# A change to a kernel

A Trainium2 kernel in raw Bass. Each change is traced through the code before it is run; then its result is given, and at the end why.

## The inputs

From the reference program:

~~~python
D_MODEL = 1024
BATCH = 1
SEQ = 1024
DEPTH = 1
DEC_BATCH = 8
DEC_SEQ = 8
PAST_LEN = 4096
PAGE_SIZE = 128
MLA_HEADS = 8
NOPE_DIM = 64
ROPE_DIM = 32
V_DIM = 64
Q_LORA = 384
KV_LORA = 256
MLA_WIDTH = MLA_HEADS * V_DIM
MLA_SCALE = (NOPE_DIM + ROPE_DIM) ** -0.5
ROPE_THETA = 10000.0
Q_BLOCK = 128
CONV_DIM = D_MODEL // 2
CONV_WIDTH = 3
MEM_LEN = 256
X_HEADS = 4
X_HEAD_DIM = 128
X_WIDTH = X_HEADS * X_HEAD_DIM
X_SCALE = X_HEAD_DIM ** -0.5
N_BRANCH = 3
NORM_EPS = 1e-6
DEEPNORM_ALPHA = (2 * DEPTH) ** 0.25
DEEPNORM_BETA = (8 * DEPTH) ** -0.25
NEG_INF = -1e30
SPLIT_SIZES = (Q_LORA, KV_LORA, ROPE_DIM, MLA_WIDTH,
               CONV_DIM, CONV_DIM, CONV_DIM, CONV_DIM,
               X_WIDTH, X_WIDTH, N_BRANCH * D_MODEL)
IN_COLS = int(sum(SPLIT_SIZES))
SPLIT_POINTS = tuple(int(v) for v in np.cumsum(SPLIT_SIZES)[:-1])
kernel_name = "hybrid_mla_shortconv_memxattn_step"
~~~

The reference program's inputs, by name, type and shape:

~~~text
x_prompt: float32 [1, 1024, 1024]
x_sample: float32 [8, 8, 1024]
mem_prompt: float32 [1, 256, 1024]
cache_ckv: float32 [1, 320, 128, 256]
cache_kr: float32 [1, 320, 128, 32]
cache_conv: float32 [1, 8, 2, 512]
cache_mem_k: float32 [1, 8, 256, 4, 128]
cache_mem_v: float32 [1, 8, 256, 4, 128]
page_table: int32 [8, 32]
w_in: float32 [1, 1024, 7328]
q_norm_g: float32 [1, 384]
kv_norm_g: float32 [1, 256]
w_uq: float32 [1, 384, 768]
w_uk: float32 [1, 256, 8, 64]
w_uv: float32 [1, 256, 8, 64]
conv_w: float32 [1, 3, 512]
w_mk: float32 [1, 1024, 512]
w_mv: float32 [1, 1024, 512]
w_p_mla: float32 [1, 512, 1024]
w_p_conv: float32 [1, 512, 1024]
w_p_x: float32 [1, 512, 1024]
w_o: float32 [1, 1024, 1024]
ln_g: float32 [1, 1024]
ln_b: float32 [1, 1024]
~~~

## The kernel

This version passes the check below. Parts that the changes do not touch are left out, as marked.

~~~python
from contextlib import ExitStack
import numpy as np
import concourse.bass as bass
from concourse import mybir
F32 = mybir.dt.float32
F32R = mybir.dt.float32r
I32 = mybir.dt.int32
ALU = mybir.AluOpType
ACT = mybir.ActivationFunctionType
AX = mybir.AxisListType.X
P = 128
BANK = 512
# ... lines 13 to 18 left out
T = SEQ + NS
# ... lines 20 to 23 left out
H, NOPE, ROPE, VD = 8, 64, 32, 64
QK = NOPE + ROPE
HALF = ROPE // 2
QL, KVL = 384, 256
QT, CT = QL // P, KVL // P
MLAW, CONVD, XH, XD = H * VD, D // 2, 4, 128
# ... lines 30 to 65 left out
def project_latents(nc, ps, a, k, at):
# ... lines 67 to 76 left out
    k["uq"], k["ukv"] = m("p2_uq", [P, QT, H * QK]), m("p2_kv", [P, 2, CT, H * VD])
# ... lines 78 to 86 left out
    assert w_at + 4 * (2 * QT * H * QK + 4 * CT * H * VD) <= w_at + 8 * KT * LAT
    m = Map(nc, w_at)
    k["uqh"], k["uql"] = m("p2_uqh", [P, QT, H * QK], F32R), m("p2_uql", [P, QT, H * QK], F32R)
    k["kvh"], k["kvl"] = m("p2_kvh", [P, 2, CT, H * VD], F32R), m("p2_kvl", [P, 2, CT, H * VD], F32R)
# ... lines 91 to 111 left out
    with ExitStack() as c:
# ... lines 113 to 202 left out
        def _(pe):
            def turn(i):
# ... lines 205 to 249 left out
            turn(0)
            turn(1)
            latents(0, [0])
            idle_products(1)
            for t in range(KT):
# ... lines 255 to 257 left out
                if t == 3 or t == 5:
                    turn(2 + (t - 3) // 2)
            for i in range(2, NT):
                latents(i, range(KT))
                if i + 2 < NT:
                    turn(i + 2)
# ... lines 264 to 466 left out
def make_qkv(nc, ps, a, k, at, block):
    uqh, uql, kvh, kvl, kr, tok = k["uqh"], k["uql"], k["kvh"], k["kvl"], k["kr"], k["tok"]
    assert at <= k["qkv_at"] - 4 * (2 * QT * H * QK + 4 * CT * H * VD)
    ch = Map(nc, at)("p2_ch", [P, 2, QT, P], F32R)
    m = Map(nc, k["qkv_low"])
    t1, t2 = m("p2_t1", [P, H, ROPE]), m("p2_t2", [P, H, ROPE])
# ... lines 473 to 484 left out
    with ExitStack() as c:
# ... lines 486 to 513 left out
        def _(pe):
            def turn(p):
# ... lines 516 to 573 left out
            turn(0)
            for p in range(LAST):
                turn(p + 1)
# ... lines 577 to 656 left out
        @block.vector
        def _(dve):
            def lo(p):
                r, s = rows(order[p]), p % 2
                dve.wait_ge(ch_done, p + 1)
                if p >= 2:
                    dve.wait_ge(q_done, p - 1)
                c0 = ps[:, 2 * s, 0:QT * P].rearrange("p (t w) -> p t w", w=P)
                c1 = ps[:, 2 * s + 1, 0:CT * P].rearrange("p (t w) -> p t w", w=P)
                low = cl[:, s, :, 0:r] if p else ch[:, s, :, NS:2 * NS]
                last = dve.tensor_tensor(low, c0[:, :, 0:r], f32(ch[:, s, :, 0:r]), ALU.subtract)
                if p:
                    tokens = slice((p - 1) * P, p * P)
                    last = dve.tensor_tensor(gl[:, :, tokens], c1, f32(gh[:, :, tokens]), ALU.subtract)
                last.then_inc(cl_done, 1)
            def rope(p):
                i = order[p]
                r = rows(i)
                if p == 0:
                    dve.wait_ge(q_low_kept, 1)
                    for half in range(2):
                        cols = slice(half * 4 * QK, (half + 1) * 4 * QK)
                        last = dve.scalar_tensor_tensor(out=k["q_s"][:, cols], in0=ps[0:NS, 6 + half, 0:4 * QK],
                                                        scalar=MLA_SCALE, in1=k["q_s"][:, cols], op0=ALU.mult, op1=ALU.add)
                    last.then_inc(q_kept, 1)
                dve.wait_ge(q_kept, p + 1)
                if p:
                    dve.wait_ge(q_rope, 2 * p)
                qr = (k["q"][:, i, :] if i < NPT else k["q_s"][:, :]).rearrange("p (h n) -> p h n", n=QK)[:, :, NOPE:QK]
                cos = k["cos"][0:r, i, :].unsqueeze(1).broadcast_to([r, H, ROPE])
                sin = k["sin"][0:r, i, :].unsqueeze(1).broadcast_to([r, H, ROPE])
                dve.tensor_tensor(t1[0:r], qr, cos, ALU.mult)
                dve.tensor_tensor(t2[0:r, :, 0:HALF], qr[:, :, HALF:ROPE], sin[:, :, 0:HALF], ALU.mult)
                dve.tensor_tensor(t2[0:r, :, HALF:ROPE], qr[:, :, 0:HALF], sin[:, :, HALF:ROPE], ALU.mult).then_inc(q_rope, 1)
                dve.wait_ge(q_rope, 2 * p + 1)
                dve.tensor_tensor(qr, t1[0:r], t2[0:r], ALU.add).then_inc(q_rope, 1)
            def head_low(n):
                dve.wait_ge(h_high, n + 1)
                src, high, low = head_ends(n)
                for to, of in zip(low, high):
                    last = dve.tensor_tensor(to, src, f32(of), ALU.subtract)
                last.then_inc(h_low, 1)
            def key_low(u):
                dve.wait_ge(first_high, u // 4 + 1)
                _, high, low = key_ends(k, u)
                dve.tensor_tensor(low, ps[0:NOPE, 6, :], f32(high), ALU.subtract).then_inc(first_low, 1)
            lo(0)
            for p in range(LAST):
                lo(p + 1)
                rope(p)
                if p == 4:
                    key_low(0)
            head_low(0)
            head_low(1)
            rope(LAST)
            key_low(4)
            head_low(2)
            head_low(3)
BLOCKS = [3, 0, 2, 1]
def prompt_attention(nc, ps, a, k, at, block):
    m = Map(nc, k["y_at"])
    k["w_mk"] = m("p4_w_mk", [P, KT, XW])
    k["mem"] = Map(nc, k["top"])("p4_mem", [P, MEM // P, D])
    m = Map(nc, at)
    qh, ql, kh, kl = k["split"]
    PR, PT, LAG = 8, 4, 3
    QB = 2 * P
    pr = m("p3_pr", [P, PR, SEQ])
    pt = m("p3_pt", [P, PT, BANK])
    low = m("p3_low", [VD, 2, QB])
    nmax, tot, rec = m("p3_nmax", [P, PR]), m("p3_tot", [P, PR]), m("p3_rec", [P, PR])
    assert m.at <= k["split_at"]
    blocks = [(h, j) for h in range(H) for j in BLOCKS]
    NB = len(blocks)
    units = [(h, 2 * j + e) for h, j in blocks for e in range(2)]
    NU = len(units)
    n_chunks = lambda n: units[n][1] // 4 + 1
    BANKS = (0, 2, 0, 1, 2, 0, 2, 3)
    bank_of = lambda n: BANKS[n % NPT]
    after = lambda n: n - (2, 2, 2, 3, 3, 2, 2, 3)[n % NPT]
# ... lines 737 to 743 stand in the diff
            return []
        return [[("chunk", g - g % 4 + b, m) for b, m in pair] for pair in PAIRS[g % 4]]
    def chunks(g):
        return [item for pair in pairs(g) for item in pair]
    by_pe = lambda g: [item for item in turns(g) if item[2] < 2]
    ring = []
    for g in range(NB + LAG):
        ring += chunks(g - LAG)[:2] + by_pe(g) + chunks(g - LAG)[2:]
    place = {r: p for p, r in enumerate(ring)}
    chunk_no = {r: c for c, r in enumerate([r for r in ring if r[0] == "chunk"])}
    turn_no = {r: c for c, r in enumerate([r for g in range(NB) for r in turns(g)])}
    block_end = [place[("chunk", g, j)] + 1 for g, (_, j) in enumerate(blocks)]
    def members(item):
        _, g, m = item
        h, j = blocks[g]
        both = [(2 * m, 0), (2 * m, 1), (2 * m + 1, 0), (2 * m + 1, 1)]
        return both if m < j else [both[0], both[1], both[3]]
    with ExitStack() as c:
        sem = lambda n: k["sem"]("p3_" + n)
        turned, hi_done, lo_done = sem("turned"), sem("hi_done"), sem("lo_done")
        pt_act, pt_dve = sem("pt_act"), sem("pt_dve")
        scored, masked, maxed, exped, recd, normed = (sem("scored"), sem("masked"), sem("maxed"), sem("exped"),
                                                      sem("recd"), sem("normed"))
        valued, low_done, y_done = sem("valued"), sem("low_done"), sem("y_done")
        mem_in, w_mk_in = sem("mem_in"), sem("w_mk_in")
        k_kept, v_kept = k["k_kept"], k["v_kept"]
        def wait_out(eng, item):
            if item[0] == "turn":
                eng.wait_ge(lo_done, turn_no[item] + 1)
            else:
                eng.wait_ge((pt_act, pt_dve)[chunk_no[item] % 2], chunk_no[item] // 2 + 1)
        def turn_ends(item):
            _, n, part = item
            cols = slice((part % 2) * BANK, (part % 2 + 1) * BANK)
            if part < 2:
                return ps[0:QK, 4 + place[item] % 2, :], qh[:, n % 2, cols], ql[:, n % 2, cols]
            raw = k["kT"][n % 2 * NOPE:(n % 2 + 1) * NOPE, n // 2, cols]
            return raw, kh[0:NOPE, n % 2, cols], kl[0:NOPE, n % 2, cols]
        def chunk_ends(item):
            w = len(members(item)) * P
            return ps[:, 4 + place[item] % 2, 0:w], pt[:, chunk_no[item] % PT, 0:w]
        @block.sync
        def _(sp):
            sp.wait_ge(k["qkv_turned"], NT)
            sp.dma_start(k["mem"][:, :, :], a["mem_prompt"][0].rearrange("(t p) d -> p t d", p=P)).then_inc(mem_in, 16)
            sp.dma_start(k["w_mk"][:, :, :], a["w_mk"][0].rearrange("(t p) n -> p t n", p=P)).then_inc(w_mk_in, 16)
            sp.wait_ge(mem_in, 16)
            sp.wait_ge(w_mk_in, 16)
        @block.tensor
        def _(pe):
            def turn(item):
                _, n, part = item
                p = place[item]
                if p >= 2:
                    wait_out(pe, ring[p - 2])
                for j in range(4):
                    i = (part % 2) * 4 + j
                    src = k["q"][:, i, n * QK:(n + 1) * QK]
                    last = pe.transpose(ps[0:QK, 4 + p % 2, j * P:(j + 1) * P], src, k["ident"][:, :])
                last.then_inc(turned, 1)
# ... lines 804 to 810 stand in the diff
                    last = pe.transpose(ps[:, 4 + p % 2, x * P:(x + 1) * P],
                                        pr[:, (2 * g + e) % PR, kt * P:(kt + 1) * P], k["ident"][:, :])
                last.then_inc(turned, 1)
            def scores(n):
                h, i = units[n]
                s, b = h % 2, bank_of(n)
                if h and n % NPT == 0:
                    pe.wait_ge(lo_done, 4 * h - 1)
                elif h and n % NPT == 2:
                    pe.wait_ge(lo_done, 4 * h)
                if n >= 2:
                    pe.wait_ge(exped, after(n) + 1)
                elif n == 0:
                    pe.wait_ge(k["h_low"], len(HEAD_PARTS))
                    pe.wait_ge(k["first_low"], 2)
                q = slice(i * P, (i + 1) * P)
                for ck in range(i // 4 + 1):
                    k0, kn = ck * BANK, min(BANK, (i + 1) * P - ck * BANK)
                    for j, (x, w) in enumerate(((qh, kh), (qh, kl), (ql, kh))):
                        last = pe.matmul(ps[:, b + ck, 0:kn], x[:, s, q], w[:, s, k0:k0 + kn],
                                         start=(j == 0), stop=(j == 2))
                last.then_inc(scored, 1)
            def values(item):
                _, g, m = item
                h, j = blocks[g]
                c = chunk_no[item]
                wait_out(pe, item)
                if c == 0:
                    pe.wait_ge(k_kept, H)
                    pe.wait_ge(v_kept, NPT)
                if m == 0 and g >= 2:
                    pe.wait_ge(y_done, g - 1)
                on = dict(start=(m == 0), stop=(m == j))
                pe.matmul(ps[0:VD, 6 + g % 2, 0:QB], k["v"][:, 2 * m, h, :], pt[:, c % PT, 0:QB], **on)
                q0 = 0 if m < j else P
                last = pe.matmul(ps[VD:2 * VD, 6 + g % 2, q0:QB], k["v"][:, 2 * m + 1, h, :],
                                 pt[:, c % PT, QB:2 * QB - q0], **on)
                last.then_inc(valued, 1)
            behind = []
            for g in range(NB + LAG):
                if g < NB:
                    scores(2 * g)
                if not pairs(g - LAG):
                    scores(2 * g + 1)
                    for item in by_pe(g):
                        turn(item)
                if g == 0:
                    pe.wait_ge(k_kept, 6)
                    keys_product(pe, ps, k, 6)
                elif g == 1:
                    pe.wait_ge(v_kept, NPT)
                    keys_product(pe, ps, k, 7)
                for x, pair in enumerate(pairs(g - LAG)):
                    for item in pair:
                        turn_probs(item)
                    if x == 0 and g < NB:
                        scores(2 * g + 1)
                    if x == 0:
                        for item in by_pe(g):
                            turn(item)
                    for item in behind:
                        values(item)
                    behind = pair
            for item in behind:
                values(item)
        @block.scalar
        def _(act):
            def high(item):
                if item[2] < 2:
                    act.wait_ge(turned, place[item] + 1)
                else:
                    act.wait_ge(k_kept, H // 2 + item[1] // 2 + 1)
                if item[1] >= 2:
                    act.wait_ge(scored, (item[1] - 1) * NPT)
                src, hi, _ = turn_ends(item)
                nc.scalar.activation(hi, src, ACT.Copy).then_inc(hi_done, 1)
            def keep(item):
                c = chunk_no[item]
                act.wait_ge(turned, place[item] + 1)
                if c >= PT:
# ... lines 891 to 908 left out
            for g in range(NB + LAG + 1):
                mine = [item for item in chunks(g - LAG) if chunk_no[item] % 2 == 0]
                if 1 <= g <= NB and g != 2:
# ... lines 912 to 916 left out
                if g < NB:
# ... lines 918 to 927 left out
        def _(dve):
# ... lines 929 to 964 left out
            for g in range(NB + LAG + 1):
                mine = [item for item in chunks(g - LAG) if chunk_no[item] % 2 == 1]
                if 1 <= g <= NB:
                    recip(2 * g - 2)
                if g < NB:
# ... lines 970 to 972 left out
                if 1 <= g <= NB:
                    recip(2 * g - 1)
                if g < NB:
# ... lines 976 to 995 left out
def decode_space(nc, k, at):
    e = {}
    m = Map(nc, at)
    e["qlat"], e["qrope"] = m("p5_qlat", [P, CT, DECB, H * DECS]), m("p5_qrope", [P, DECB, H * DECS])
    e["mask"] = m("p5_mask", [H * DECS, DECB, NS])
# ... lines 1001 to 1004 left out
    e["end"] = k["top"] + 4 * QT * H * QK - 4 * ROWK * NAT * KVL
# ... lines 1006 to 1010 left out
    e["q_rows"] = Map(nc, k["q_rows_at"])("p5_q_rows", [P, 2, KVL // 32, H * DECS])
# ... lines 1012 to 1022 left out
    h, part = n // 2, slice(n % 2 * 4, n % 2 * 4 + 4)
# ... lines 1024 to 1050 left out
def cross_prompt(nc, ps, a, k, at, e, clear_old, block):
# ... lines 1052 to 1060 left out
    wukT, qsT = m("p5_wukT", [NOPE, H, KVL]), m("p5_qsT", [NOPE, H, NS])
# ... lines 1062 to 1066 left out
    assert m.at <= TOP - 4 * 2 * CT * H * VD
# ... lines 1068 to 1071 left out
    with ExitStack() as c:
# ... lines 1073 to 1109 left out
        def _(pe):
# ... lines 1111 to 1129 left out
            for h in range(H):
# ... lines 1131 to 1133 left out
            for t in range(CT):
                for j in range(H // 2):
# ... lines 1136 to 1362 left out
def decode_attention(nc, ps, a, k, at, e, late, clear_old, block):
    R = H * DECS
    HK = BANK // 2
    NB = KVL // 32
# ... lines 1367 to 1370 left out
    m = Map(nc, at + 8 * S * P * (NB + 1))
# ... lines 1372 to 1379 left out
    oT = m("p5_oT", [P, CT, H, NS])
# ... lines 1381 to 1388 left out
    with ExitStack() as c:
# ... lines 1390 to 1427 left out
        def _(pe):
# ... lines 1429 to 1446 left out
            def scores(n, part):
# ... lines 1448 to 1464 left out
                if NB - 1 not in part:
# ... lines 1466 to 1512 left out
            for n in range(0, NG, S):
# ... lines 1514 to 1518 left out
                if p == 0:
                    scores(n, range(NB))
                    turn_side(0)
                    turn_probs(0)
                elif p > 0 and p % G == 0:
                    scores(n, range(NB // 2))
                    turn_side(p // G)
                    turn_probs(p)
                    scores(n, range(NB // 2, NB))
                else:
                    scores(n, range(NB))
# ... lines 1530 to 1547 left out
            for h in range(H):
# ... lines 1549 to 1552 left out
        def out_cols(b):
            src = ps[:, SIDE, R:(1 + CT) * R].rearrange("p (t h w) -> p t h w", h=H, w=DECS)
# ... lines 1555 to 1847 left out
def cross_decode(nc, ps, a, k, at, e, block):
# ... lines 1849 to 1869 left out
    with ExitStack() as c:
# ... lines 1871 to 1899 left out
        def _(pe):
            def turn(b):
# ... lines 1902 to 1950 left out
            for r in range(DECB + 3):
                in_step(((r, turn), (r - 1, scores), (r - 2, turn_probs), (r - 3, values), (r - 4, turn_out)))
# ... lines 1953 to 2032 left out
def merge(nc, ps, a, k, e, block):
# ... lines 2034 to 2048 left out
    ring = slabs("p7_ring", ring_at, [P, T])
# ... lines 2050 to 2093 left out
    with ExitStack() as c:
# ... lines 2095 to 2143 left out
        def _(sp):
# ... lines 2145 to 2156 left out
            def load_gate(p):
# ... lines 2158 to 2162 left out
                if bi < 2:
# ... lines 2164 to 2167 left out
                    sp.dma_start(ring[p % 4][:, :], k["g_kept"][BRANCHES[bi], d]).then_inc(ring_in[p % 4], 16)
# ... lines 2169 to 2439 left out
        def _(dve):
# ... lines 2441 to 2573 left out
            for p in range(NJ):
                bi, d = divmod(p, KT)
                for n, (t0, tn) in enumerate(PIECES):
# ... lines 2577 to 2582 left out
                    else:
                        dve.wait_ge(ring_in[p % 4], 16 * (p // 4 + 1))
                        gate = ring[p % 4][:, t0:t0 + tn]
# ... lines 2586 to 2653 left out
def hybrid_step(nc, a):
    with ExitStack() as c:
# ... lines 2656 to 2672 left out
        k["q_kept"] = nc.dram_tensor("q_kept", [DECB, 32, KVL // 32, H * DECS], F32).ap()
        small = keep.at
        k |= {"ssq": keep("ssq", [P, NT, 2]), "q_s": keep("q_s", [NS, H * QK]), "qx_s": keep("qx_s", [P, XH, NS])}
# ... lines 2676 to 2678 left out
        k["y_x"], k["y_mla"] = keep("y_x", [P, XH, T]), keep("y_mla", [P, H // 2, T])
# ... lines 2680 to 2682 left out
        k["top"] = TOP - 4 * (QT * H * QK + 2 * CT * H * VD)
# ... lines 2684 to 2692 left out
        k["q"] = attn("q", [P, NPT, H * QK])
        k["kT"] = attn("kT", [P, H // 2, SEQ])
        k["gh"] = attn("gh", [P, CT, SEQ], F32R)
        k["v"] = attn("v", [P, NPT, H, VD])
# ... lines 2697 to 2704 left out
        before = len(sems)
# ... lines 2706 to 2715 left out
def tables():
# ... lines 2717 to 2726 left out
    new = np.full((H, DECS, DECB, DECB, DECS), NEG)
# ... lines 2728 to 2730 left out
    new = new.reshape(H * DECS, DECB, NS)
# ... lines 2732 to 2755 left out
~~~

## The check

Each version is built for the chip and then run in the instruction-level simulator with its race detector on. The run must end, and the outputs must be finite and agree with the reference within bounds. A version can fail by a data race, a semaphore race, a deadlock, NaN or inf, wrong values, a read of memory that it has not written, or a refusal by the build. The simulator fills memory that was never written with NaN and refuses most reads of bytes that still belong to an earlier tile.

## Change 1, to the kernel above

~~~diff
--- before.py
+++ after.py
@@ -737,7 +737,8 @@
     assert all(n_chunks(n) == 1 for n in range(NU) if n % NPT in (2, 3, 6, 7))
     def turns(g):
         h = g // 4 + 1
-        return [("turn", h, part) for part in ((1,), (2, 3), (0,), ())[g % 4]] if g < NB and h < H else []
+        parts = ((1,), (2, 3), (0,), ()) if g >= 4 else ((), (), (1, 2), (3, 0))
+        return [("turn", h, part) for part in parts[g % 4]] if g < NB and h < H else []
     PAIRS = [[((0, 0), (0, 1)), ((0, 2), (0, 3))], [((1, 0), (2, 0))], [((2, 1), (2, 2))], [((3, 0), (3, 1))]]
     def pairs(g):
         if not 0 <= g < NB:
@@ -804,7 +805,8 @@
             def turn_probs(item):
                 _, g, m = item
                 p = place[item]
-                wait_out(pe, ring[p - 2])
+                if p >= 2:
+                    wait_out(pe, ring[p - 2])
                 if m == 0:
                     pe.wait_ge(normed, 2 * g + 2)
                 for x, (kt, e) in enumerate(members(item)):
~~~

### Trace

1. Hunk 1 alters `turns(g)`: for `g >= 4` the parts stay `((1,), (2, 3), (0,), ())`; for g = 0..3 (head 1) they become `((), (), (1, 2), (3, 0))`. It touches `turn_no`, `ring`, `place`, banks 4 and 5, slot 1 of `qh/ql/kh/kl`, `turned`, `hi_done` and `lo_done`. Hunk 2 puts `if p >= 2` before `wait_out(pe, ring[p - 2])` in `turn_probs`.

2. Numbering of turns. The old head-1 order was 1, 2, 3, 0 and the new one is also 1, 2, 3, 0, with `turn_no` 0..3. Does `pe.wait_ge(lo_done, 4 * h - 1)` still cover scores(8)? Value 3 means parts 1, 2 and 3: query columns 512..1023 and all keys. Units 8 and 9 have i = 6, 7. Unit 10 has i = 0 and waits for 4, which adds part 0. Both thresholds keep their meaning.

3. New ring. The loop appends `chunks(g - LAG)[:2] + by_pe(g) + chunks(g - LAG)[2:]`. At g=0 and g=1 it adds nothing. At g=2 it adds turn(1,1), place 0. At g=3, chunks(0) has four items: c0 and c1 get places 1 and 2, turn(1,0) gets place 3, c2 and c3 get places 4 and 5. Formerly c0 and c1 had places 2 and 3 after both turns. At g=4, block 1's chunk and block 2's first chunk take 6 and 7, and turn(2,1) takes 8.

4. Is the guard needed and safe? c0 has p=1, where `ring[-1]` would name the last chunk; the guard skips that. Place 1 is the first ring use of bank 5, so no ring occupant precedes it. Earlier the first use was a turn with `if p >= 2` false, issued at g=2. The new one comes later, behind scores(0)'s `h_low` and `first_low` waits and `normed` 2. Other old users of bank 5 stand in omitted lines, but nothing printed moves an access earlier.

5. PE order against places. At g=2 `pairs(-1)` is empty, so scores(4), scores(5), then turn place 0. At g=3: scores(6), places 1 and 2, scores(7), turn place 3, places 4 and 5, then values for c0 and c1. This agrees with the ring, so each `turned >= place + 1` names the right transpose.

6. Bank reuse. Place 2 waits for ring[0], `lo_done` 1. Place 3 waits for c0, `pt_act` 1. Place 4 waits for c1, `pt_dve` 1. Place 5 waits for turn(1,0), `lo_done` 4. Place 6 waits for c2, `pt_act` 2. Every overwrite of bank 4 or 5 follows its reader's increment.

7. Could those waits form a cycle? ACT's `high` of part 0 needs `turned` 4, thus c0 kept first. The unchanged g=4 already demands this: turn(2,1) follows two chunks and waits for the even one, so ACT keeps it before that `high`. The new case is c2 and c3 behind the turn. Place 5 needs `lo_done` 4, so DVE must subtract part 0 before it keeps c3. If it kept both odd chunks first, it would hang.

8. DVE's exact order is in omitted lines 970 to 995, so this is not decided by print. The ring split at two chunks and PE's `x == 0` placement both provide for a turn between pairs, although the old schedule never had turns together with four chunks. With DVE order c1, low parts, c3, the chain closes: c0, place 3, high, low, place 5, c3.

9. Keys. Parts 2 and 3 read `kT` directly. `high` waits `k_kept >= 4 + 0 + 1 = 5`; moved later, this is only easier to meet. PE has also waited for 6 at g=0. Slot 1 holds no earlier split head in this phase, so no `scored` wait is missing for item[1]=1.

10. Middle and end. For g >= 4 parts are identical, chunks keep their numbers and parity, and the total count of places is unchanged. The count before g=4 was 2 turns plus 4 chunks, still 6, so place parity afterwards is the same. `pt` slots, `block_end` from block 0 on and the last trips do not move. The new operands are the same legal transposes and copies.

11. Balance. No printed line gives a race, stale read or wrong threshold. The riskiest new access is turn(1,0) in bank 5 between c0/c1 and c2/c3; `wait_out(pe, ring[p - 2])` orders its memory. The remaining risk is a hang from DVE's unprinted order at g=3. The forecast is a pass, with deadlock as the principal alternative.

Verdict before the run: it passes the check (chance of passing: 69 in 100).

### Result

The version passed the check. It also gave the right result on a Trainium2 chip.

## Why change 1 passed

A near version deadlocked:

~~~text
DeadlockException: Deadlock detected!
simulate(): machine quiescent with 33 timeline(s) still parked — deadlock:
  core 0 I-2216: parked on SemWait { wait: SyncWait { sync_type: semaphore, id: 176, ant_name: Some("p3_pt_dve"), wait_mode: sem_ge_imm, wait_value: Some(40), wait_reg: None }, receive_overhead_ns: 12 }
  core 0 I-3301: parked on SemWait { wait: SyncWait { sync_type: semaphore, id: 172, ant_name: Some("p3_turned"), wait_mode: sem_ge_imm, wait_value: Some(2), wait_reg: None }, receive_overhead_ns: 8 }
[cut]
~~~

From that version to this one:

~~~diff
--- before.py
+++ after.py
@@ -806,5 +806,6 @@
                 _, g, m = item
                 p = place[item]
-                wait_out(pe, ring[p - 2])
+                if p >= 2:
+                    wait_out(pe, ring[p - 2])
                 if m == 0:
                     pe.wait_ge(normed, 2 * g + 2)
~~~

The place most likely to break is the first probability transpose. With head 1's turns now `((), (), (1, 2), (3, 0))`, only `("turn", 1, 1)` enters `ring` before block 0's chunks, so the first chunk has place 1 instead of 2. `ring[p - 2]` then becomes `ring[-1]`, which Python reads as the last entry.

The ring holds 10 chunks per four blocks, 80 in all. The last is number 79, which is odd, so `wait_out` would ask for `pt_dve` at 79 // 2 + 1 = 40. That is the near version's parked wait: `p3_pt_dve`, value 40, likely on the tensor engine. The other parked wait, `p3_turned` at 2, is place 1 plus 1, likely the scalar engine's `keep` of that same first chunk. The tensor engine waits for the phase's last chunk before transposing its first one.

`if p >= 2:` skips this wait. Nothing is lost, because place 1 is the ring's first use of bank 5. In the kernel before the change the unguarded line was safe because two turns held places 0 and 1. The rule comes from the code's indexing, and the message confirms it.

From place 2 on, `ring[p - 2]` names the earlier user of the same bank.

The trace in hindsight. The forecast was right. Step 4 decided it: it found that `ring[-1]` would name the last chunk and that place 1 has no earlier ring occupant. It did not work out the value 40, which the near version's message shows. The places in step 3, the waits in step 6 and the count of 6 in step 10 recount correctly. Steps 7 and 8 rested on the vector engine's left-out order: place 5 needs `lo_done` 4, so part 0's low half must precede the keep of c3. The completed run settles that no hang arises there. Step 4 also left earlier users of bank 5 to omitted lines; the pass with the race detector on shows no conflict in the simulator, and the chip run gave the right result.

To carry over. When a schedule change moves items earlier in a ring, recompute the first item's index for each `ring[p - 2]` reader, since a negative index silently names an item at the ring's end (`ring[-1]` the last) and can turn a reuse wait into a deadlock.
